# A change to a kernel

A Trainium2 kernel in raw Bass. Each change is traced through the code before it is run; then its result is given, and at the end why.

## The inputs

From the reference program:

~~~python
D_MODEL = 1024
BATCH = 1
SEQ = 256
DEPTH = 1
HEAD_DIM = 64
N_HEADS_MOBA = 8
N_HEADS_FOX = 8
MOBA_WIDTH = N_HEADS_MOBA * HEAD_DIM
FOX_WIDTH = N_HEADS_FOX * HEAD_DIM
MIX_WIDTH = MOBA_WIDTH + FOX_WIDTH
IN_WIDTH = 3 * MOBA_WIDTH + 3 * FOX_WIDTH + N_HEADS_FOX
MOBA_BLOCK = 256
MOBA_TOPK = 3
MOBA_QCHUNK = 64
FOX_QBLOCK = 128
N_BUCKETS = 32
MAX_DISTANCE = 128
N_MEM = 256
XATTN_HEADS = 4
XATTN_HEAD_DIM = D_MODEL // XATTN_HEADS
PEER_HEADS = 8
PEER_NKEYS = 128
PEER_N_EXPERTS = PEER_NKEYS * PEER_NKEYS
PEER_TOPK = 16
PEER_DKEY = 128
PEER_TOKEN_CHUNK = 128
EPS = 1e-6
NEG_INF = -1e30
kernel_name = "hymba_moba_fox_peer_layer"
_drawn_inputs = setup_inputs
def setup_inputs(seed: int = 0) -> dict:
    key = jax.random.key(seed)
    ks = jax.random.split(key, 24)
    nrm = lambda k, shape, s: jax.random.normal(k, shape, jnp.float32) * s
    gain = lambda k, shape: 1.0 + 0.01 * jax.random.normal(k, shape, jnp.float32)
    L = DEPTH
    return {
        "x": nrm(ks[0], (BATCH, SEQ, D_MODEL), 1.0),
        "mem": nrm(ks[1], (BATCH, N_MEM, D_MODEL), 1.0),
        "norm_mix": gain(ks[2], (L, D_MODEL)),
        "w_in": nrm(ks[3], (L, D_MODEL, IN_WIDTH), D_MODEL ** -0.5),
        "b_forget": 2.0 + 0.1 * jax.random.normal(ks[4], (L, N_HEADS_FOX), jnp.float32),
        "rel_bias": nrm(ks[5], (N_BUCKETS, N_HEADS_MOBA), 0.5),
        "g_moba_out": gain(ks[6], (L, MOBA_WIDTH)),
        "g_fox_out": gain(ks[7], (L, FOX_WIDTH)),
        "w_out": nrm(ks[8], (L, MIX_WIDTH, D_MODEL), MIX_WIDTH ** -0.5),
        "norm_xattn": gain(ks[9], (L, D_MODEL)),
        "norm_mem": gain(ks[10], (L, D_MODEL)),
        "w_xq": nrm(ks[11], (L, D_MODEL, D_MODEL), D_MODEL ** -0.5),
        "w_xk": nrm(ks[12], (L, D_MODEL, D_MODEL), D_MODEL ** -0.5),
        "w_xv": nrm(ks[13], (L, D_MODEL, D_MODEL), D_MODEL ** -0.5),
        "w_xo": nrm(ks[14], (L, D_MODEL, D_MODEL), D_MODEL ** -0.5),
        "norm_ffn": gain(ks[15], (L, D_MODEL)),
        "w_peer_query": nrm(ks[16], (L, D_MODEL, PEER_HEADS * PEER_DKEY), D_MODEL ** -0.5),
        "peer_subkeys_1": nrm(ks[17], (L, PEER_HEADS, PEER_NKEYS, PEER_DKEY // 2), (PEER_DKEY // 2) ** -0.5),
        "peer_subkeys_2": nrm(ks[18], (L, PEER_HEADS, PEER_NKEYS, PEER_DKEY // 2), (PEER_DKEY // 2) ** -0.5),
        "peer_expert_down": nrm(ks[19], (L, PEER_N_EXPERTS, D_MODEL), D_MODEL ** -0.5),
        "peer_expert_up": nrm(ks[20], (L, PEER_N_EXPERTS, D_MODEL), PEER_HEADS ** -0.5),
        "norm_final": gain(ks[21], (D_MODEL,)),
    }
def setup_inputs(seed=0):
    import zlib
    import numpy as np
    out = dict(_drawn_inputs(seed))
    spreads = {}
    factors = {'norm_mix': 3.129,
     'g_moba_out': 5.164,
     'g_fox_out': 5.415,
     'norm_xattn': 8.0,
     'norm_mem': 8.0,
     'norm_ffn': 35.944,
     'norm_final': 30.019}
    for name, (base, spread) in spreads.items():
        noise = np.random.default_rng([zlib.crc32(name.encode()), seed]).standard_normal(out[name].shape)
        drawn = base * np.exp(spread * noise) if base else spread * noise
        out[name] = __import__('jax').numpy.asarray(drawn.astype(out[name].dtype))
    for name, factor in factors.items():
        out[name] = (out[name] * factor).astype(out[name].dtype)
    return out
~~~

## The kernel

This version passes the check below. Parts that the changes do not touch are left out, as marked.

~~~python
import math
from contextlib import ExitStack
import numpy as np
import concourse.bass as bass
from concourse import mybir
P = 128
D = 1024
SEQ = 256
T = SEQ // P
M = 256
KC = D // P
HD = 64
NH = 8
BLK = 512
XH_N, XHD = 4, 256
PH, PK = 8, 16
NKEY = 128
N_BUCKETS, MAX_DISTANCE = 32, 128
EPS = 1e-6
NEG = -1e30
W_SLOTS = 6
MEM_SLOT = 5
HC = BLK // 2
NS = 6
NB = 2
RINGS = ((0, 6), (48, 8), (72, 10), (92, 12))
RING = RINGS[-1][1]
SIDE_END = 128 + 2 * RING
LAG = 4
SPT = PH * PK
FDIST = 384
def bucket_rows():
    max_exact = N_BUCKETS // 2
    rows = np.zeros((N_BUCKETS + 1, FDIST), np.float32)
    for m in range(FDIST):
        d = (SEQ - 1) - m
        if d < 0:
            rows[N_BUCKETS, m] = NEG
            continue
        b = d
        if d >= max_exact:
            b = min(max_exact + int(math.log(d / max_exact) / math.log(MAX_DISTANCE / max_exact)
                                    * (N_BUCKETS - max_exact)), N_BUCKETS - 1)
        rows[b, m] = 1.0
    return rows
def hybrid_layer(nc, A, out, bias_scratch):
    f32, i32, u32, f32r = mybir.dt.float32, mybir.dt.int32, mybir.dt.uint32, mybir.dt.float32r
    ALU, ACT, AX = mybir.AluOpType, mybir.ActivationFunctionType, mybir.AxisListType
    expert_rows = A["expert_rows"]
    blocks = []
    for name, cols in (("w_in", 6), ("w_xk", 2), ("w_xv", 2), ("w_out", 2), ("w_xq", 2), ("w_xo", 2)):
        blocks += [(name, b) for b in range(cols)]
    SLOT = dict(zip(blocks, (0, 1, 2, 3, 4, 0, 1, 2, 3, 4, 0, 1, 2, 3, 4, MEM_SLOT)))
    NTH = {key: [k for k in blocks if SLOT[k] == SLOT[key]].index(key) + 1 for key in blocks}
    BEFORE = {key: [k for k in blocks if SLOT[k] == SLOT[key]][NTH[key] - 2] for key in blocks if NTH[key] > 1}
    halves = [(name, b, i) for name, b in blocks if name in ("w_xk", "w_xv", "w_in") for i in range(2)]
    HN = {key: q for q, key in enumerate(halves)}
    def half_job(q):
        name, b, i = halves[q]
        return {"w_xk": ("mK", b, i), "w_xv": ("mV", b, i), "w_in": ("winv" if i == 0 else "wina", b, i)}[name]
    def HN_of(st):
        return HN[({"mK": "w_xk", "mV": "w_xv"}[st[0]], st[1], st[2])]
    def quarters(name, t, i):
        return [(name, t, i, part) for part in range(4)]
    def high(q):
        return [("high", q, 0)] if q < len(halves) else []
    def low(q):
        return [("low", q, 0)] if q < len(halves) else []
    def head(t, h):
        return ([("PT", t, h)], [("S", t, h + 2)] if h + 2 < 2 * NH else [], [("O", t, h - 1)] if h else [])
    def whole_head(t, h):
        return sum(head(t, h), [])
    W_HALVES = 12
    main = [("root_h", 0, 0), ("scale_h", 0, 0), ("root_h", 1, 0), ("scale_h", 1, 0), ("gains", 0, 0),
            ("hT", 0, 0), ("hT", 1, 0), ("h_high", 0, 0), ("high_first", 0, 0), ("h_high", 1, 0), ("low_first", 0, 0),
            ("h_low", 0, 0), ("hT", 0, 1), ("h_low", 1, 0), ("high_first", 0, 1), ("hT", 1, 1), ("h_high", 0, 1),
            ("h_high", 1, 1), ("low_first", 0, 1), ("h_low", 0, 1), ("h_low", 1, 1), ("high", 1, 0), ("low", 1, 0),
            ("bias", 0, 0), ("f_parts", 0, 0)]
    beside = {1: ([("root_m", 0, 0)], [("scale_m", 0, 0)]), 2: ([("memT", 0, 0), ("memT", 0, 1)], []),
              3: ([("root_m", 0, 1)], [("m_parts", 0, 0), ("scale_m", 0, 1)]),
              4: ([("memT", 1, 0), ("memT", 1, 1)], []), 5: ([], [("m_parts", 1, 0)]),
              6: ([], [("forget", 0, 0)]), 8: ([], [("fsum", 0, 0)])}
    for q in range(W_HALVES):
        early, late = beside.get(q, ([], []))
        main += [half_job(q)] + (high(q + 2) + early + low(q + 2) + late if q < W_HALVES - 1 else [])
    fill = sum([quarters(*half_job(q)) for q in range(W_HALVES, len(halves) - 1)], [])
    main += [("S", 0, 0), ("S", 0, 1)] + high(W_HALVES + 1)
    late = low(W_HALVES + 1)
    for h in range(2 * NH):
        pt, s_next, o_before = head(0, h)
        now = fill[:1] if h % 4 == 3 else fill[:2]
        fill = fill[len(now):]
        ended = [HN_of(st) for st in now if st[3] == 3]
        main += now[:1] + pt + s_next + late + now[1:] + o_before
        main += [st for q in ended for st in high(q + 2)]
        late = [st for q in ended for st in low(q + 2)]
        main += {6: [("skT", 0, 0), ("skT", 0, 1)], 9: [("o_out", 0, 0), ("o_root", 0, 0), ("o_scale", 0, 0)],
                 13: [("oT", 0, 0)]}.get(h, [])
    main += late + [("O", 0, 2 * NH - 1), ("o_out", 0, 1), ("o_root", 0, 1)]
    wout, xq = [quarters("wout", 0, b) for b in range(2)], [quarters("xq", 0, b) for b in range(2)]
    last = quarters(*half_job(len(halves) - 1))
    main += wout[0][:2] + [("S", 1, 0)] + wout[1][:2] + [("S", 1, 1), ("o_scale", 0, 1), ("oT", 0, 1)]
    main += head(1, 0)[0] + head(1, 0)[1] + wout[0][2:3] + whole_head(1, 1) + wout[0][3:] + whole_head(1, 2)
    main += wout[1][2:3] + whole_head(1, 3) + wout[1][3:]
    main += last[:1] + [("xT", 0, 0)] + last[1:2] + [("xT", 0, 1), ("root_x", 0, 0)]
    for part in range(4):
        main += (last[part:part + 1] if part > 1 else []) + xq[0][part:part + 1] + whole_head(1, 4 + part)
        main += [("rstd_x", 0, 0)] if part == 1 else []
    main += xq[1][:1] + [("xS", 0, 0)] + xq[1][1:2] + [("xS", 0, 1), ("xnorm", 0, 0)] + whole_head(1, 8)
    main += xq[1][2:3] + [("xPT", 0, 0), ("xnorm", 0, 1)] + xq[1][3:] + [("xPT", 0, 1), ("xO", 0, 0)]
    main += whole_head(1, 9) + [("xS", 0, 2), ("xO", 0, 1)] + whole_head(1, 10) + whole_head(1, 11)
    main += [("xS", 0, 3), ("xnorm", 0, 2)] + whole_head(1, 12) + [("xPT", 0, 2), ("xnorm", 0, 3)] + whole_head(1, 13)
    main += [("xPT", 0, 3), ("xO", 0, 2)] + whole_head(1, 14) + [("xO", 0, 3)] + whole_head(1, 15)
    main += [("O", 1, 2 * NH - 1)]
    main += [("o_out", 1, 0), ("o_root", 1, 0), ("o_out", 1, 1), ("o_root", 1, 1), ("o_scale", 1, 0), ("o_scale", 1, 1)]
    rest = [quarters("wout", 1, b) for b in range(2)]
    main += [("xo", 0, 0), ("oT", 1, 0), ("oT", 1, 1), ("xo", 0, 1), ("pT", 0, 0), ("y_start", 0, 0), ("square_p", 0, 0),
             ("pT", 0, 1), ("start", 0, 0), ("wq_first", 0, 0), ("sc_first", 0, 0), ("sc_first", 0, 1),
             ("y_start", 0, 1), ("root_p", 0, 0), ("top", 0, 0)]
    main += rest[1] + [("wq", 0, 0), ("sc", 0, 0), ("sc", 0, 1)] + rest[0]
    slots = [((11, 14, 16, 18), ("wq", 0, 1)), (12, ("root_x", 1, 0)),
             (13, ("xT", 1, 0)), (13, ("xT", 1, 1)), (16, ("rstd_x", 1, 0)), (23, ("sc", 0, 2)), (24, ("sc", 0, 3)),
             ((25, 27, 30, 32), ("xq", 1, 0)), ((35, 37, 40, 42), ("xq", 1, 1))]
    for h in range(XH_N):
        slots += [(46 + 4 * h, ("xS", 1, h)), (51 + 4 * h, ("xnorm", 1, h)), (53 + 4 * h, ("xPT", 1, h)),
                  (58 + 4 * h, ("xO", 1, h))]
    slots += [((74, 76, 79, 81), ("xo", 1, 0)), ((84, 86, 89, 91), ("xo", 1, 1)),
              (95, ("square_p", 1, 0)), (95, ("pT", 1, 0)), (95, ("pT", 1, 1)),
              (96, ("root_p", 1, 0)), (99, ("rstd_p", 1, 0)), ((99, 101, 103, 105), ("wq", 1, 0)),
              (109, ("sc", 1, 0)), (110, ("sc", 1, 1)), ((131, 134, 136, 139), ("wq", 1, 1)),
              (144, ("sc", 1, 2)), (145, ("sc", 1, 3))]
    OWN = ("root_x", "rstd_x", "xnorm", "square_p", "root_p", "rstd_p")
    def after_slot(n, products):
        own = []
        for i, (at, st) in enumerate(slots):
            if products and isinstance(at, tuple):
                own += [(i, st + (part,)) for part, when in enumerate(at) if when == n]
            elif products:
                own += [(i, st + (None,))] if at == n else []
            else:
                last = at[-1] if isinstance(at, tuple) else at
                own += [(i, st)] if (last if st[0] in OWN else last + LAG) == n else []
        own.sort(key=lambda e: (e[1][0] in ("xPT",), e[0]))
        return [st for _, st in own]
    def buffer(n):
        since, size = [r for r in RINGS if r[0] <= n][-1]
        return (n - since) % size
    def users(n):
        return [m for m in range(n) if buffer(m) == buffer(n)]
    FREED_BY = {2: ("wout", 1, 1), 4: ("wout", 1, 0), 6: ("xq", 1, 1), 8: ("xO", 1, XH_N - 1), 10: ("xo", 1, 1)}
    def block_heads(t, b):
        return range(1 if t == 0 and b == 0 else 4 * b, 4 * b + 4)
    TOP = ("keys", "key places", "keys out", "more keys", "more key places", "candidates", "sums", "sum places",
           "sums out", "more sums", "more sum places", "pairs", "ones", "picks", "experts", "gates")
    CHOICE = ("pairs", "ones", "picks", "experts")
    FIRST_TOP = TOP[:8] + tuple("first " + part for part in CHOICE) + TOP[8:11] + tuple(
        "last " + part for part in CHOICE) + TOP[15:]
    top_at = {}
    for H in range(1, T * PH):
        for j, part in enumerate(TOP):
            if H == 1:
                n = 2 + j // 2
            elif H == PH:
                n = SPT - 14 + j // 2
            elif H in (4, PH + 1):
                n = (41 if H == 4 else SPT - 6) + 3 * j // 4
            else:
                n = (H - 1) * PK - (7 if H < 4 else 10) + j
            top_at.setdefault(n, []).append((part, H))
    def whole(steps, part):
        return [st[:3] for st in steps if len(st) == 3 or st[3] in (None, part)]
    ordered = whole(main + [st for n in range(SIDE_END) for st in after_slot(n, True)], 0)
    late_query = [("wq", 1, 1), ("sc", 1, 2), ("sc", 1, 3)]
    m_jobs = [st for st in ordered if st[0] in ("mK", "mV") or st[0] in ("wout", "xq") and st[1] == 0]
    m_jobs += late_query
    v_jobs = [st for st in ordered if st not in m_jobs and
              st[0] in ("gains", "memT", "hT", "forget", "skT", "winv", "S", "oT", "wout", "xT", "xO", "xo")]
    a_jobs = [st for st in ordered if st not in m_jobs and
              st[0] in ("bias", "wina", "PT", "xS", "xPT", "xq", "pT", "wq", "sc", "wq_first", "sc_first")]
    MN = {key: n for n, key in enumerate(m_jobs)}
    VN = {key: n for n, key in enumerate(v_jobs)}
    AN = {key: n for n, key in enumerate(a_jobs)}
    ctx = ExitStack()
    with ctx:
        def sb(name, shape, dt=f32):
            return ctx.enter_context(nc.sbuf_tensor(name, shape, dt))
        def pb(name, shape, dt=f32):
            return ctx.enter_context(nc.psum_tensor(name, shape, dt))
        def sem(name):
            return ctx.enter_context(nc.semaphore(name))
        first = ExitStack()
        with first:
            W_r, SPARE_r, QKVB_r, XH_r, SG_r, diag_r = [
                first.enter_context(nc.sbuf_tensor(name + "_r", shape, f32r))
                for name, shape in (("weights", [P, W_SLOTS, KC * BLK]), ("spare", [P, 4, D]), ("qkvb", [P, 8, D]),
                                    ("x_and_h", [P, T, 2, D]), ("scaled_gffn", [P, 2, D]), ("diag", [P, NS, P]))]
        W = sb("weights", [P, W_SLOTS, KC * BLK])
        SPARE = sb("spare", [P, 4, D])
        QKVB = sb("qkvb", [P, 8, D])
        XH = sb("x_and_h", [P, T, 2, D])
        SG = sb("scaled_gffn", [P, 2, D])
        diag = sb("diag", [P, NS, P])
        Q = QKVB[:, 0:2, :].rearrange("p t (c x) -> p t c x", c=KC)
        K = QKVB[:, 2:4, :].rearrange("p t (c x) -> p t c x", c=KC)
        V = QKVB[:, 4:6, :]
        B = QKVB[:, 6:8, :].rearrange("p a (h x) -> p (a h) x", h=4)
        X = [XH[:, t, 0, :] for t in range(T)]
        HTpage = [XH[:, t, 1, :] for t in range(T)]
        HT = [h.rearrange("p (c x) -> p c x", c=KC) for h in HTpage]
        KM = sb("mem_k", [P, KC, M])
        VM = sb("mem_v", [P, 2, D])
        XS = SG[:, 0, :]
        XQ = XS[:, :].rearrange("p (c x) -> p c x", c=KC)
        gffn = SG[:, 1, :]
        ident = sb("ident", [P, P])
        FM = sb("fox_mask", [P, SEQ])
# ... lines 217 to 220 left out
        XPT = sb("x_probs_t", [P, 2, M])
        skT = sb("subkeys_t", [P, PH, NKEY])
        grow = PT[0:40, 0, 0:P]
        gcol = sb("gain_cols", [P, 40])
# ... lines 225 to 253 left out
        IDX = sb("expert_idx", [P, 3, PK], i32)
        GATE = sb("gates", [P, 3, PK])
        dots = sb("dots", [P, NS])
        gel = sb("gelu", [P, NS])
        wgt = sb("wgt", [P, NS])
        small, small_r = [of[0:NH, :, :].rearrange("p (a b) x -> p a (b x)", a=3) for of in (diag, diag_r)]
        pick_r = sb("pick_rows", [NH, NH], f32r)
        cand = Ssb[:, 0, :]
        sc = Ssb[:, 1, :].rearrange("p (a x) -> p a x", a=2)
        ROWS = [QKVB[:, 2 * i:2 * i + 2, :].rearrange("p a x -> p (a x)") for i in range(NB)]
        for b in (1, 0):
# ... lines 265 to 267 left out
        def wslot(name, b):
            return SLOT[(name, b)]
        def wblk(name, b):
            return W[:, wslot(name, b), :].rearrange("p (k c) -> p k c", k=KC)
        SALL = [XH[:, 0, :, :].rearrange("p a x -> p (a x)"), W[:, wslot("w_xq", 1), 0:2 * D]]
        QR = [XS[:, :].rearrange("p (h x) -> p h x", h=PH),
              W[:, wslot("w_xq", 0), 0:D].rearrange("p (h x) -> p h x", h=PH)]
        gfin = W[:, wslot("w_xo", 0), 0:D]
        sk_nat = gffn[:, :].rearrange("p (h x) -> p h x", h=PH)
        brow = Pr[0:NH, :, :].rearrange("p a x -> p (a x)")[:, 0:FDIST]
        onehot = Ssb[0:N_BUCKETS + 1, :, :].rearrange("p a x -> p (a x)")[:, 0:FDIST]
        YS = X
# ... lines 280 to 286 left out
        def half_block(q, of):
            wname, b, half = halves[q]
            return of[:, wslot(wname, b), :].rearrange("p (k c) -> p k c", k=KC)[:, :, half * HC:(half + 1) * HC]
# ... lines 290 to 295 left out
        YP = [y, v_pair]
        HP = [hp, a_pair]
# ... lines 298 to 319 left out
        top_in, top_exp, idx_ready, gate_ready = sem("top_in"), sem("top_e"), sem("idx_ready"), sem("gate_ready")
        row_in = [sem(f"row_in{i}") for i in range(RING)]
        dot_done, gelu_done, diag_done, up_used = (sem("dot_done"), sem("gelu_done"), sem("diag_done"),
                                                   sem("up_used"))
# ... lines 324 to 326 left out
        def bank_of(key):
            if key in MN:
                return mb[MN[key] % 2]
            return vb[VN[key] % 2] if key in VN else ab[AN[key] % 2]
        def full(key):
            if key in MN:
                return m_full, MN[key] + 1
            return (v_full, VN[key] + 1) if key in VN else (a_full, AN[key] + 1)
        def freed(key):
            if key in MN:
                by_vector = key[0] == "wout"
                return (m_added if by_vector else m_free,
                        len([k for k in m_jobs[:MN[key] + 1] if (k[0] == "wout") == by_vector]))
            return (v_free, VN[key] + 1) if key in VN else (a_free, AN[key] + 1)
        roots = [st for st in ordered if st[0] in ("root_m", "root_h", "o_root", "root_x", "root_p")]
        roots += [("root_y", 0, 0), ("root_y", 1, 0)]
        BY_STEPS = [st for st in roots if st[1] == 1 and st[0] in ("root_x", "root_p")] + [("root_y", 0, 0)]
        SUMS = {key: n + 1 for n, key in enumerate(roots)}
        SQ = {key: n + 1 for n, key in enumerate(st for st in roots if st not in BY_STEPS)}
        scales = [st for st in whole(main, 3) + [st for _, st in slots]
                  if st[0] in ("scale_m", "scale_h", "o_scale")]
        XN = {key: n + 1 for n, key in enumerate(scales)}
        SN = {key[1:]: n for n, key in enumerate(st for st in main if st[0] == "S")}
        def col(name, t, i):
            return {"root_m": i, "root_h": 2 + t, "o_root": 4 + 2 * t + i, "root_x": 8 + 2 * t,
                    "root_p": 9 + 2 * t, "root_y": 12 + t}[name]
        ROWS += [W[:, wslot("w_xq", b), 2 * D:4 * D] for b in range(2)]
        ROWS += [KM[:, :, :].rearrange("p c x -> p (c x)"), VM[:, :, :].rearrange("p a x -> p (a x)")]
        ROWS += [W[:, wslot("w_xo", 1), 2 * D * i:2 * D * (i + 1)] for i in range(2)]
        def rms(name, t):
            return stat[:, col(name, t, 0):col(name, t, 0) + 1]
        MEM = [MEMS[:, 0, m, :] for m in range(2)]
        MEMT = [MEMS[:, 1, m, :].rearrange("p (c x) -> p c x", c=KC) for m in range(2)]
        block = ctx.enter_context(nc.Block())
        def load_gain(engine, r):
            name, lo, n = (("norm_mix", 0, 8), ("g_moba_out", 8, 4), ("g_fox_out", 12, 4), ("norm_xattn", 16, 8),
                           ("norm_mem", 24, 8), ("norm_ffn", 32, 8))[r]
            engine.dma_start(grow[lo:lo + n, :], A[name][0].rearrange("(k p) -> k p", p=P)).then_inc(ld_gain, 16)
        @block.sync
        def _(sp):
            def used_up(name, b):
                if name == "w_out":
                    return full(("wout", 1, b))
                return full(({"w_xk": "mK", "w_xv": "mV", "w_in": "wina"}[name], b, 1))
            def load_block(name, b):
                key = (name, b)
                if key in BEFORE:
                    sp.wait_ge(*used_up(*BEFORE[key]))
                src = A[name][0].rearrange("(k p) c -> p k c", p=P)[:, :, b * BLK:(b + 1) * BLK]
                sp.dma_start(W[:, SLOT[key], :].rearrange("p (k c) -> p k c", k=KC), src)\
                    .then_inc(w_full[SLOT[key]], 16)
# ... lines 378 to 381 left out
            for half, landed in enumerate((w_first, w_full[SLOT[("w_in", 0)]])):
                own = slice(half * HC, (half + 1) * HC)
                sp.dma_start(wblk("w_in", 0)[:, :, own], A["w_in"][0].rearrange("(k p) c -> p k c", p=P)[:, :, own])\
                    .then_inc(landed, 16)
            sp.wait_ge(rel_one, 1)
# ... lines 387 to 419 left out
            for b in range(2):
                if b == 1:
                    sp.wait_ge(o_full, 2 * T)
                sp.dma_start(w_query[b], A["w_peer_query"][0].rearrange("(k p) c -> p k c", p=P)
                             [:, :, b * BLK:(b + 1) * BLK]).then_inc(ld_query[b], 16)
            sp.wait_ge(v_full, VN[("xo", 1, 0)] + 1)
            sp.dma_start(gfin, A["norm_final"].rearrange("(a d) -> a d", a=1).broadcast_to([P, D]))\
                .then_inc(ld_gfin, 16)
# ... lines 428 to 432 left out
        def _(pool):
            def link(ins, n):
                ins.then_inc(pool_ch, 1)
                pool.wait_ge(pool_ch, n)
            link(pool.memset(ident[:], 0.0), 1)
            pool.affine_select(out=ident[:], in_=ident[:], compare_op=ALU.not_equal, fill=1.0, base=0,
                               pattern=[[-1, P]], channel_multiplier=1).then_inc(id_ready, 1)
            pool.memset(relb[:], 1.0).then_inc(rel_one, 1)
            pool.memset(eps[:], EPS).then_inc(eps_ready, 1)
            link(pool.memset(FM[:], 0.0), 2)
            pool.affine_select(out=FM[:], in_=FM[:], compare_op=ALU.is_ge, fill=NEG, base=P,
                               pattern=[[-1, SEQ]], channel_multiplier=1).then_inc(fm_ready, 1)
            pool.iota(iota16[:], [[1, PK]], base=0, channel_multiplier=0,
                      allow_small_or_imprecise_dtypes=True).then_inc(io_ready, 1)
            for n in range(T * SPT):
                H, k = n // PK, n % PK
                if n == 0:
                    pool.wait_ge(idx_ready, 1)
                elif n == 8 or n > 8 and k == 0:
                    pool.wait_ge(idx_ready, H + 2)
                if users(n):
                    pool.wait_ge(up_used, users(n)[-1] + 1)
                elif buffer(n) in FREED_BY:
                    pool.wait_ge(*full(FREED_BY[buffer(n)]))
                pool.indirect_dma_start(ROWS[buffer(n)], None, expert_rows,
                                        bass.IndirectOffsetOnAxis(ap=IDX[:, H % 3, k:k + 1], axis=0))\
                    .then_inc(row_in[buffer(n)], 16)
        @block.scalar
        def _(act):
# ... lines 462 to 466 left out
            def square(key, src, junk):
                norm_n[0] += 1
                n = col(*key)
                nc.scalar.activation(junk, src, ACT.Square, scale=D ** -0.5 if key in BY_STEPS else 1.0,
                                     accum_out=stat[:, n:n + 1]).then_inc(sum_done, 1)
            def root(key, src, junk, width):
                square(key, src, junk)
                root_of_sum(key, width)
            def root_of_sum(key, width):
                n = col(*key)
                if key in BY_STEPS:
                    return
                act.wait_ge(sum_done, norm_n[0])
                nc.scalar.activation(stat[:, n:n + 1], stat[:, n:n + 1], ACT.Sqrt, bias=eps[:, 0:1],
                                     scale=1.0 / width).then_inc(sq_done, 1)
            def job(key):
                act.wait_ge(*full(key))
                return bank_of(key)
            def step(name, t, i):
# ... lines 486 to 510 left out
                elif name == "h_high":
                    own = slice(i * BLK, (i + 1) * BLK)
                    act.wait_ge(*freed(("hT", t, i)))
                    act.copy(HH_r[:, t, own], H_whole[:, t, own]).then_inc(hh_ready, 1)
                elif name == "high_first":
                    own = slice(4 * i, 4 * i + 4)
                    act.wait_ge(w_first, 16)
                    act.copy(WH_r[0][:, own, :], half_block(0, W)[:, own, :]).then_inc(first_high, 1)
                elif name == "high":
                    wname, b, half = halves[t]
# ... lines 521 to 578 left out
                elif name == "square_p":
                    act.wait_ge(v_free, VN[("xo", t, 1)] + 1)
                    square(("root_p", t, 0), X[t], XS[:, :])
                elif name == "root_p":
# ... lines 583 to 601 left out
            def top_softmax(H):
                act.wait_ge(top_in, H + 1)
                nc.scalar.activation(texp[:], tv[:], ACT.Exp, bias=tneg[:, 0:1], scale=rms("root_p", H // PH),
                                     accum_out=tsum[:, 0:1])\
                    .then_inc(top_exp, 1)
            def weight(n):
                i, H, k = n % NS, n // PK, n % PK
                act.wait_ge(dot_done, n + 1)
                nc.scalar.activation(gel[:, i:i + 1], dots[:, i:i + 1], ACT.Gelu, scale=rms("root_p", n // SPT)).then_inc(gelu_done, 1)
                act.wait_ge(gelu_done, n + 1)
                if k == 0:
# ... lines 613 to 616 left out
                if n >= NS:
                    act.wait_ge(up_used, n - NS + 1)
                nc.scalar.activation(diag[:, i, :], ident[:, :], ACT.Copy, scale=wgt[:, i:i + 1])\
                    .then_inc(diag_done, 1)
            for st in whole(main, 3):
                step(*st)
            for n in range(T * SPT):
# ... lines 624 to 630 left out
                if n == SPT + NB:
                    act.wait_ge(up_used, SPT)
                    root(("root_y", 0, 0), YP[0][:, :], HTpage[0], D)
            nc.scalar.activation(stat[:, 15:16], eps[:, 0:1], ACT.Sqrt)
            act.wait_ge(up_used, T * SPT)
            root(("root_y", 1, 0), YP[1][:, :], HTpage[1], D)
        @block.vector
        def _(dve):
            chain = [0]
            def link(ins):
                ins.then_inc(dve_ch, 1)
                chain[0] += 1
                dve.wait_ge(dve_ch, chain[0])
            def job(key):
                dve.wait_ge(*full(key))
                return bank_of(key)
            def rstd(key):
                c = col(*key)
                if key in BY_STEPS:
                    return rsqrt_by_steps(key, stat[:, c:c + 1])
                dve.wait_ge(sq_done, SQ[key])
                link(nc.vector.reciprocal(stat[:, c:c + 1], stat[:, c:c + 1]))
                return stat[:, c:c + 1]
# ... lines 654 to 668 left out
            def gained(key, half, dst, c0):
                src = job(key)
                gain = gcol[:, c0 + 4 * half:c0 + 4 * half + 4].unsqueeze(2).broadcast_to([P, 4, P])
                nc.vector.tensor_tensor(dst[:, 4 * half:4 * half + 4, :],
                                        src[:, :].rearrange("p (c x) -> p c x", c=4),
                                        gain, ALU.mult).then_inc(freed(key)[0], 1)
            def step(name, t, i):
                key = (name, t, i)
                if name == "top":
                    dve.wait_ge(io_ready, 1)
                    dve.wait_ge(a_free, AN[("sc_first", 0, 1)] + 1)
                    for part in FIRST_TOP:
                        if part == "sums out":
                            rstd(("root_p", 0, 0))
                        top_part(part, 0)
                if name == "gains":
# ... lines 685 to 701 left out
                elif name == "h_low":
                    own = slice(i * BLK, (i + 1) * BLK)
                    dve.wait_ge(hh_ready, T * i + t + 1)
                    nc.vector.tensor_tensor(HL_r[:, t, own], H_whole[:, t, own], HH_r[:, t, own].bitcast(f32),
                                            ALU.subtract).then_inc(hl_ready, 1)
                elif name == "low_first":
                    own = slice(4 * i, 4 * i + 4)
                    dve.wait_ge(first_high, i + 1)
                    nc.vector.tensor_tensor(half_block(0, W_r)[:, own, :], half_block(0, W)[:, own, :],
                                            WH_r[0][:, own, :].bitcast(f32), ALU.subtract).then_inc(first_low, 1)
                elif name == "f_parts":
                    dve.wait_ge(hh_ready, 2 * T + 1)
# ... lines 714 to 767 left out
                elif name == "o_out":
                    own = slice(i * NH, (i + 1) * NH)
                    dve.wait_ge(p_ready, SN[(t, i * NH + NH - 1)] + 1)
                    link(nc.vector.reciprocal(rinv[:, t, own], rsum[:, t, own]))
                    dve.wait_ge(o_full, 2 * t + i + 1)
                    nc.vector.tensor_tensor(
                        HTpage[t][:, i * BLK:(i + 1) * BLK].rearrange("p (h x) -> p h x", h=NH),
                        y[:, i * BLK:(i + 1) * BLK].rearrange("p (h x) -> p h x", h=NH),
                        rinv[:, t, own].unsqueeze(2).broadcast_to([P, NH, HD]),
                        ALU.mult).then_inc(o_raw, 1)
                elif name == "o_scale":
# ... lines 779 to 781 left out
                elif name == "oT":
                    gained(key, i, HT[t], 8)
                elif name in ("wout", "xo"):
                    src = job(key)
                    part = X[t][:, i * BLK:(i + 1) * BLK]
                    nc.vector.tensor_tensor(part, src[:, :], part, ALU.add).then_inc(freed(key)[0], 1)
                elif name == "rstd_x":
                    rstd(("root_x", t, 0))
                elif name == "rstd_p":
                    rstd(("root_p", t, 0))
                elif name == "xT":
                    gained(key, i, HT[t], 16)
                elif name == "xS":
                    n = t * XH_N + i
                    src, m = job(key), xnmx[:, n % 2:n % 2 + 1]
                    link(nc.vector.tensor_reduce(m, src[:, 0:M], AX.X, ALU.max, negate=True))
                    nc.vector.tensor_scalar(m, m, rms("root_x", t), None, ALU.mult).then_inc(xmax, 1)
                elif name == "xnorm":
                    n = t * XH_N + i
                    dve.wait_ge(a_free, AN[("xS", t, i)] + 1)
                    link(nc.vector.reciprocal(xinv[:, n % 2:n % 2 + 1], xsum[:, n % 2:n % 2 + 1]))
                    nc.vector.tensor_scalar(XPr[:, n % 2, :], XPr[:, n % 2, :], xinv[:, n % 2:n % 2 + 1], None,
                                            ALU.mult).then_inc(xp, 1)
                elif name == "xO":
                    src = job(key)
                    nc.vector.tensor_copy(XQ[:, 2 * i:2 * i + 2, :],
                                          src[:, 0:2 * P].rearrange("p (c x) -> p c x", c=2)).then_inc(v_free, 1)
                elif name == "pT":
                    gained(key, i, HT[t], 32)
                elif name == "start":
                    dve.wait_ge(*freed(("xq", 0, 1)))
                    dve.wait_ge(ld_gffn, 16)
                    nc.vector.tensor_tensor(HP[0][:, :], X[0], gffn[:, :], ALU.mult).then_inc(hp_ready, 1)
            top_n = [0]
            def t_mark(ins):
                ins.then_inc(top_ch, 1)
                top_n[0] += 1
                return top_n[0]
            def after(k):
                dve.wait_ge(top_ch, k)
            top_mark = {}
            def top_part(part, H):
                H3, scores = H % 3, static_scores(H)
                lo = 8 if part.startswith("more") else 0
                ks = slice(0, PK)
                if part.startswith(("first", "last")):
                    ks = slice(0, 8) if part.startswith("first") else slice(8, PK)
                    part = part.split()[1]
                nk = ks.stop - ks.start
                side = [sc[:, s, :] if lo else scores[:, s * NKEY:(s + 1) * NKEY] for s in range(2)]
                if part in ("keys", "more keys"):
                    if lo == 0:
# ... lines 834 to 844 left out
                elif part == "keys out":
                    for s in range(2):
                        after(top_mark["key places"])
                        ins = nc.vector.match_replace(sc[:, s, :], kv[:, s, 0:8], side[s], -3e38)
                        top_mark["keys out"] = t_mark(ins)
                elif part == "candidates":
# ... lines 851 to 859 left out
                elif part in ("sum places", "more sum places"):
# ... lines 861 to 863 left out
                    if lo:
                        nc.vector.tensor_scalar(tneg[:, 0:1], tv[:, 0:1], -1.0, rms("root_p", H // PH),
                                                ALU.mult, ALU.mult).then_inc(top_in, 1)
                elif part == "sums out":
# ... lines 868 to 890 left out
                                                   in1=picked[:, 1, ks], op0=ALU.mult, op1=ALU.add)\
                        .then_inc(idx_ready, 1)
                elif part == "gates":
                    dve.wait_ge(top_exp, H + 1)
                    after(t_mark(nc.vector.reciprocal(tinv[:, :], tsum[:, :])))
                    nc.vector.tensor_scalar(GATE[:, H3, :], texp[:, :], tinv[:, 0:1], None, ALU.mult)\
                        .then_inc(gate_ready, 1)
                    dve.sem_clear(top_ch)
            def static_scores(H):
                return SALL[H // PH][:, (H % PH) * 2 * NKEY:(H % PH + 1) * 2 * NKEY]
            def dot(n):
                i, rows = n % NS, ROWS[buffer(n)][:, 0:D]
                dve.wait_ge(row_in[buffer(n)], 16 * (len(users(n)) + 1))
                if n >= NS:
                    dve.wait_ge(gelu_done, n - NS + 1)
                nc.vector.tensor_tensor_reduce(out=rows, in0=HP[n // SPT][:, :], in1=rows,
                                               scale=1.0, scalar=0.0, op0=ALU.mult, op1=ALU.add,
                                               accum_out=dots[:, i:i + 1]).then_inc(dot_done, 1)
            def start_second():
                dve.wait_ge(a_free, len(a_jobs))
                nc.vector.tensor_tensor(HP[1][:, :], X[1], gffn[:, :], ALU.mult).then_inc(hp_ready, 1)
            def finish(t, rows):
                r = rstd(("root_y", t, 0))
                dve.wait_ge(ld_gfin, 16)
                nc.vector.scalar_tensor_tensor(out=YS[t], in0=rows, scalar=r, in1=gfin,
                                               op0=ALU.mult, op1=ALU.mult).then_inc(out_ready, 1)
            for st in whole(main, 3):
                step(*st)
            scores_from = {1: ("sc", 0, 1), 4: ("sc", 0, 3), PH: ("sc", 1, 1), PH + 4: ("sc", 1, 3)}
            for n in range(T * SPT):
                if n == SPT:
                    start_second()
                if n % SPT == 0:
                    dve.wait_ge(hp_ready, n // SPT + 1)
                dot(n)
                if n < SIDE_END:
                    for st in after_slot(n, False):
                        step(*st)
                for part, H in top_at.get(n, []):
                    if part == "keys" and H in scores_from:
                        dve.wait_ge(*freed(scores_from[H]))
                    top_part(part, H)
                if n == SPT + NS:
                    finish(0, YP[0][:, :])
            finish(1, YP[1][:, :])
        assert buffer(SPT) == 0 and RING % NS == 0
        @block.tensor
        def _(pe):
            def bank_for(key):
                before = MN if key in MN else VN if key in VN else AN
                jobs = m_jobs if key in MN else v_jobs if key in VN else a_jobs
                if before[key] >= 2:
                    pe.wait_ge(*freed(jobs[before[key] - 2]))
                return bank_of(key)
            def weights(name, b):
                pe.wait_ge(w_full[SLOT[(name, b)]], 16 * NTH[(name, b)])
                return wblk(name, b)
            def transposes(key, rows, half):
                bank = bank_for(key)
                for c in range(4):
                    k = 4 * half + c
                    ins = nc.tensor.transpose(bank[:, c * P:(c + 1) * P], rows[:, k * P:(k + 1) * P], ident[:, :])
                ins.then_inc(full(key)[0], 1)
            def product(bank, lo, n, lhs, rhs, chunks=KC, some=None):
                for k in some or range(chunks):
                    ins = nc.tensor.matmul(bank[:, lo:lo + n], lhs(k), rhs(k), start=(k == 0), stop=(k == chunks - 1))
                return ins
            def split_product(bank, lo, n, a_high, a_low, b_high, b_low, some=range(KC), first=False):
                for k in some:
                    if first and k % 4 == 0:
                        pe.wait_ge(first_low, k // 4 + 1)
                        pe.wait_ge(hl_ready, T * (k // 4 + 1))
                    for p, (a, b) in enumerate(((a_high, b_high), (a_high, b_low), (a_low, b_high))):
                        ins = nc.tensor.matmul(bank[:, lo:lo + n], a(k), b(k),
                                               start=(k == 0 and p == 0), stop=(k == KC - 1 and p == 2))
                return ins
            def h_high(k):
                return HH_r[:, :, k * P:(k + 1) * P]
            def h_low(k):
                return HL_r[:, :, k * P:(k + 1) * P]
            def mem_high(k):
                return MH_r[:, :, k * P:(k + 1) * P]
            def mem_low(k):
                return ML_r[:, :, k * P:(k + 1) * P]
            def half_product(bank, q, high, low, rows, part=None):
                w_low, w_high = half_block(q, W_r), WH_r[q % 2]
                if q and part in (None, 0):
                    pe.wait_ge(low_ready, q)
                some = range(KC) if part is None else range(4 * (part % 2), 4 * (part % 2) + 4)
                for c in range(2) if part is None else [part // 2]:
                    if rows:
# ... lines 982 to 987 left out
            def quarter(part):
                return range(4) if part is None else range(part, part + 1)
            def step(name, t, i, part=None):
# ... lines 991 to 1052 left out
                elif name == "O":
                    n = SN[(t, i)]
                    pe.wait_ge(a_free, AN[("PT", t, i)] + 1)
                    if t and i % NH == 0:
                        pe.wait_ge(o_raw, 2 * (t - 1) + i // NH + 1)
                    for j in range(t + 1):
# ... lines 1059 to 1077 left out
                elif name == "xT":
                    pe.wait_ge(*freed(("wout", t, i)))
                    transposes(key, X[t], i)
                elif name == "xq":
                    w, bank = wblk("w_xq", i), bank_of(key)
                    if begins:
# ... lines 1084 to 1088 left out
                    if ends:
                        ins.then_inc(full(key)[0], 1)
                elif name == "xS":
                    pe.wait_ge(*freed(("xq", t, i // 2)))
                    pe.wait_ge(*freed(("mK", i // 2, i % 2)))
                    bank = bank_for(key)
                    product(bank, 0, M, lambda j: XQ[:, 2 * i + j, :], lambda j: KM[:, 2 * i + j, :], 2)\
                        .then_inc(a_full, 1)
                elif name == "xPT":
                    n = t * XH_N + i
                    pe.wait_ge(xp, n + 1)
# ... lines 1100 to 1103 left out
                    ins.then_inc(a_full, 1)
                elif name == "xO":
                    pe.wait_ge(a_free, AN[("xPT", t, i)] + 1)
                    pe.wait_ge(*freed(("mV", i // 2, i % 2)))
                    bank = bank_for(key)
# ... lines 1109 to 1112 left out
                    ins.then_inc(v_full, 1)
                elif name == "xo":
                    w, bank = wblk("w_xo", i), vb[VN[key] % 2]
                    if begins:
                        weights("w_xo", i)
                        pe.wait_ge(v_free, VN[("xO", t, XH_N - 1)] + 1)
                        bank_for(key)
                    for c in quarter(part):
                        ins = product(bank, 0, BLK, lambda k: XQ[:, k, :], lambda k: w[:, k, :],
                                      some=range(2 * c, 2 * c + 2))
                    if ends:
                        ins.then_inc(v_full, 1)
                elif name == "pT":
                    pe.wait_ge(*freed(("xo", t, i)))
                    transposes(key, X[t], i)
                elif name == "y_start":
                    pe.wait_ge(*freed(("xo", t, i)))
                    pe.wait_ge(o_raw, 2 * T)
                    y_start(t, i)
                elif name in ("wq", "wq_first"):
                    w, bank = w_query[i], bank_of(key)
                    if begins:
                        pe.wait_ge(ld_query[i], 16)
                        pe.wait_ge(*freed(("pT", t, 0 if name == "wq_first" else 1)))
                        if key == late_query[0]:
                            pe.wait_ge(dot_done, SPT)
                        bank_for(key)
                    if name == "wq_first":
                        product(bank, 0, P, lambda k: w[:, k, 0:P], lambda k: HT[t][:, k, :], some=range(4))
                        pe.wait_ge(*freed(("pT", t, 1)))
                        ins = product(bank, 0, P, lambda k: w[:, k, 0:P], lambda k: HT[t][:, k, :], some=range(4, KC))
                    for c in quarter(part) if name == "wq" else []:
                        if 4 * i + c in block_heads(t, i):
                            ins = product(bank, c * P, P, lambda k: w[:, k, c * P:(c + 1) * P],
                                          lambda k: HT[t][:, k, :])
                    if ends:
                        ins.then_inc(full(key)[0], 1)
                elif name in ("sc", "sc_first"):
                    quad, lo = i // 2, (i % 2) * HD
                    pe.wait_ge(*freed(("wq" if name == "sc" else "wq_first", t, quad)))
                    bank = bank_for(key)
                    for h in block_heads(t, quad) if name == "sc" else range(1):
                        hh = h - 4 * quad
                        ins = nc.tensor.matmul(bank[:, hh * NKEY:(hh + 1) * NKEY], QR[t][lo:lo + HD, h, :],
                                               skT[lo:lo + HD, h, :], start=True, stop=True)
                    ins.then_inc(full(key)[0], 1)
            def y_start(t, b):
                nc.tensor.matmul(YP[t][:, b * BLK:(b + 1) * BLK], ident[:, :], X[t][:, b * BLK:(b + 1) * BLK],
                                 start=True, stop=False)
            def up(n, i, r, t, last):
                pe.wait_ge(diag_done, n + 1)
                for b in range(2):
                    ins = nc.tensor.matmul(YP[t][:, b * BLK:(b + 1) * BLK], diag[:, i, :],
                                           ROWS[r][:, D + b * BLK:D + (b + 1) * BLK], start=False, stop=last)
                ins.then_inc(up_used, 1)
            def flat_up(n):
                up(n, n % NS, buffer(n), n // SPT, n % SPT == SPT - 1)
            def warm(products):
                for _ in range(products):
                    nc.tensor.matmul(y[:, 0:P], ident[:, :], ident[:, :], start=True, stop=True)
            pe.wait_ge(id_ready, 1)
            warm(8)
            for st in main:
                step(*st)
                if st == ("hT", 0, 0):
                    warm(2)
                if st == ("hT", 1, 1):
                    warm(6)
            for n in range(SPT):
                flat_up(n)
                for st in after_slot(n, True):
                    step(*st)
            pe.wait_ge(v_free, len(v_jobs))
            for b in range(2):
                y_start(1, b)
            for n in range(SPT, SIDE_END):
                flat_up(n)
                for st in after_slot(n, True):
# ... lines 1191 to 1196 left out
INPUTS = ["x", "mem", "norm_mix", "w_in", "b_forget", "rel_bias", "g_moba_out", "g_fox_out", "w_out", "norm_xattn",
          "norm_mem", "w_xq", "w_xk", "w_xv", "w_xo", "norm_ffn", "w_peer_query", "peer_subkeys_1",
          "peer_subkeys_2", "peer_expert_down", "peer_expert_up", "norm_final"]
def kernel(**inputs):
# ... lines 1201 to 1209 left out
    for key, a in arrays.items():
        aps[key[3:]] = nc.dram_tensor(key, a.shape, mybir.dt.from_np(a.dtype), kind="ExternalInput").ap()
    out = nc.dram_tensor("out", (1, SEQ, D), mybir.dt.float32, kind="ExternalOutput").ap()
    bias_scratch = nc.dram_tensor("bias_scratch", (NH, P, FDIST), mybir.dt.float32).ap()
# ... lines 1214 to 1217 left out
~~~

## The check

Each version is built for the chip and then run in the instruction-level simulator with its race detector on. The run must end, and the outputs must be finite and agree with the reference within bounds. A version can fail by a data race, a semaphore race, a deadlock, NaN or inf, wrong values, a read of memory that it has not written, or a refusal by the build. The simulator fills memory that was never written with NaN and refuses most reads of bytes that still belong to an earlier tile.

## Change 1, to the kernel above

~~~diff
--- before.py
+++ after.py
@@ -23,9 +23,9 @@
 HC = BLK // 2
 NS = 6
 NB = 2
-RINGS = ((0, 6), (48, 8), (72, 10), (92, 12))
+RINGS = ((0, 6), (48, 8), (80, 10), (100, 12))
 RING = RINGS[-1][1]
-SIDE_END = 128 + 2 * RING
+SIDE_END = 148
 LAG = 4
 SPT = PH * PK
 FDIST = 384
@@ -117,18 +117,19 @@
     main += [("xo", 0, 0), ("oT", 1, 0), ("oT", 1, 1), ("xo", 0, 1), ("pT", 0, 0), ("y_start", 0, 0), ("square_p", 0, 0),
              ("pT", 0, 1), ("start", 0, 0), ("wq_first", 0, 0), ("sc_first", 0, 0), ("sc_first", 0, 1),
              ("y_start", 0, 1), ("root_p", 0, 0), ("top", 0, 0)]
-    main += rest[1] + [("wq", 0, 0), ("sc", 0, 0), ("sc", 0, 1)] + rest[0]
-    slots = [((11, 14, 16, 18), ("wq", 0, 1)), (12, ("root_x", 1, 0)),
+    main += rest[1] + rest[0]
+    slots = [((0, 0, 1, 2), ("wq", 0, 0)), (3, ("sc", 0, 0)), (3, ("sc", 0, 1)), ((11, 14, 16, 18), ("wq", 0, 1)), (12, ("root_x", 1, 0)),
              (13, ("xT", 1, 0)), (13, ("xT", 1, 1)), (16, ("rstd_x", 1, 0)), (23, ("sc", 0, 2)), (24, ("sc", 0, 3)),
-             ((25, 27, 30, 32), ("xq", 1, 0)), ((35, 37, 40, 42), ("xq", 1, 1))]
+             ((28, 31, 33, 36), ("xq", 1, 0)), ((38, 41, 43, 46), ("xq", 1, 1))]
     for h in range(XH_N):
-        slots += [(46 + 4 * h, ("xS", 1, h)), (51 + 4 * h, ("xnorm", 1, h)), (53 + 4 * h, ("xPT", 1, h)),
-                  (58 + 4 * h, ("xO", 1, h))]
-    slots += [((74, 76, 79, 81), ("xo", 1, 0)), ((84, 86, 89, 91), ("xo", 1, 1)),
-              (95, ("square_p", 1, 0)), (95, ("pT", 1, 0)), (95, ("pT", 1, 1)),
-              (96, ("root_p", 1, 0)), (99, ("rstd_p", 1, 0)), ((99, 101, 103, 105), ("wq", 1, 0)),
-              (109, ("sc", 1, 0)), (110, ("sc", 1, 1)), ((131, 134, 136, 139), ("wq", 1, 1)),
-              (144, ("sc", 1, 2)), (145, ("sc", 1, 3))]
+        slots += [(47 + 5 * h, ("xS", 1, h)), (52 + 5 * h, ("xnorm", 1, h)), (54 + 5 * h, ("xPT", 1, h)),
+                  (59 + 5 * h, ("xO", 1, h))]
+    slots += [((78, 80, 82, 84), ("xo", 1, 0)), ((86, 88, 90, 92), ("xo", 1, 1)),
+              (96, ("square_p", 1, 0)), (97, ("pT", 1, 0)), (97, ("pT", 1, 1)),
+              (97, ("root_p", 1, 0)), (100, ("rstd_p", 1, 0)), ((101, 103, 105, 107), ("wq", 1, 0)),
+              (111, ("sc", 1, 0)), (112, ("sc", 1, 1)), ((130, 132, 135, 137), ("wq", 1, 1)),
+              (141, ("sc", 1, 2)), (142, ("sc", 1, 3))]
+    HURRIED = (("wq", 0, 0), ("sc", 0, 0), ("sc", 0, 1))
     OWN = ("root_x", "rstd_x", "xnorm", "square_p", "root_p", "rstd_p")
     def after_slot(n, products):
         own = []
@@ -139,7 +140,7 @@
                 own += [(i, st + (None,))] if at == n else []
             else:
                 last = at[-1] if isinstance(at, tuple) else at
-                own += [(i, st)] if (last if st[0] in OWN else last + LAG) == n else []
+                own += [(i, st)] if (last if st[0] in OWN else last + (1 if st in HURRIED else LAG)) == n else []
         own.sort(key=lambda e: (e[1][0] in ("xPT",), e[0]))
         return [st for _, st in own]
     def buffer(n):
@@ -158,12 +159,10 @@
     top_at = {}
     for H in range(1, T * PH):
         for j, part in enumerate(TOP):
-            if H == 1:
-                n = 2 + j // 2
-            elif H == PH:
-                n = SPT - 14 + j // 2
-            elif H in (4, PH + 1):
-                n = (41 if H == 4 else SPT - 6) + 3 * j // 4
+            if H in (1, PH):
+                n = (5 if H == 1 else SPT - 11) + j // 2
+            elif H in (2, 4, PH + 1, PH + 2):
+                n = {2: 13, 4: 41, PH + 1: SPT - 3, PH + 2: SPT + 9}[H] + 3 * j // 4
             else:
                 n = (H - 1) * PK - (7 if H < 4 else 10) + j
             top_at.setdefault(n, []).append((part, H))
@@ -933,7 +932,7 @@
                 if n == SPT + NS:
                     finish(0, YP[0][:, :])
             finish(1, YP[1][:, :])
-        assert buffer(SPT) == 0 and RING % NS == 0
+        assert buffer(SIDE_END) == 0 and RING % NS == 0
         @block.tensor
         def _(pe):
             def bank_for(key):
~~~

### Trace

1. The diff in order.
- `RINGS` becomes (0,6),(48,8),(80,10),(100,12): it changes `buffer`, `users`, and the `ROWS` and `row_in` indices.
- `SIDE_END` goes from 152 to 148: the side loops, and `ordered`.
- `main` loses `wq(0,0)`, `sc(0,0)` and `sc(0,1)`. They enter `slots`, which touches the `ab` banks, `a_full`, `a_free`, QR[0] and SALL[0].
- Second-tile slots shift: xq, xS, xnorm, xPT, xO, xo, square_p, pT, root_p, rstd_p, wq, sc.
- `HURRIED` makes three consumers run one slot after their product instead of `LAG`.
- `top_at` gets new slots for H = 1, 2, 8, 9, 10: top buffers, `top_ch`, IDX, GATE.
- The assertion tests `buffer(SIDE_END)`.

2. Ring arithmetic. `(n - since) % size` gives buffer(47)=5, buffer(48)=0, buffer(79)=31%8=7, buffer(80)=0, buffer(99)=9, buffer(100)=0, buffer(128)=4, buffer(148)=0. The assertion holds. Does anything need buffer(128)=0? `flat_up`, `dot` and the gather loop all call `buffer(n)`. The left-out tail of the PE loop is not judged.

3. Reuse of a row buffer. Gather 80 has its last user at 72 and waits `up_used` 73. Gather 86 (buffer 6) has last user 78 and waits 79. Gather 100 waits 91. Gather 128 (buffer 4) has last user 116 and waits 117. `dot` waits 16*(users+1) on that buffer's own semaphore, and the earlier transfer was consumed before the next gather was issued. The full-increment rule of the Trainium skill's "DMA: Bandwidth & Descriptors" is therefore kept, and no two gathers share one count.

4. First use of borrowed buffers.
- Buffer 6 starts at n=54, and the gather waits `full(("xq",1,1))`, whose last part follows `flat_up(46)`. Can this cycle? Gathers up to 53 need at most `up_used` 48 and are issued earlier; `flat_up(46)` needs only row 46. No cycle. Buffer 7 follows in pool order.
- Buffer 8 (KM) starts at n=88 and waits for xO(1,3), slot 59+15=74. The last KM read, xS(1,3), is at 62. Buffer 9 (VM) is read last by that same xO.
- Buffer 10 starts at n=110 and waits for xo(1,1), which ends at slot 92. ROWS[10] and ROWS[11] lie in that weight slot.

5. The moved products. Slot 0 emits parts 0 and 1, slot 1 part 2, slot 2 part 3. Part 0 has head 0, not in `block_heads(0,0)` = 1..3, so `ins` is unset there. Is it used? Only under `if ends`, and part 3 assigns it. Part 0 waits `freed(pT(0,1))`. `ordered` keeps part 0, so `a_jobs` runs wq_first, sc_first 0, sc_first 1, wq00, sc00, sc01, wq01, the PE order.

6. `HURRIED` handshake. The wq00 consumer is at slot 3, those of sc00 and sc01 at 4. PE slot 3 waits `freed(wq00)`. ACT reaches that after diag 3, which needs dot 3 only, while `flat_up(3)` has its diag already. sc01's bank wait is wq00's free, already met. DVE's `keys` for H=1 sits at n=5 and waits `freed(sc(0,1))`; ACT supplies it at slot 4 from `dot_done` 5, incremented before. Both orders close without needing a later DVE instruction. The ACT loop body is left out, so the placement comes from `after_slot`.

7. Bytes written by the moved scores. SALL[0] columns 256..1023 cover X[0]. Its PE reader `y_start(0,1)` precedes them in the PE stream, and the TensorE page says MATMULs complete in program order, so ACT's wait on `a_full` covers that read. DVE's read in `start` precedes dot 0. HT[0] is read by wq00 and by wq01 up to slot 18, and overwritten by sc02/sc03 consumed at 27 and 28. QR[0] in XS is last read at slot 24; xq(1,0) is consumed at 40.

8. The xq and attention chain for t=1. xq(1,0) opens at 28; the job two earlier, sc02, is consumed at 27. xq(1,1) opens at 38, with sc03 freed at 28. Consumption is at 40 and 50. xS0 at 47 needs xq(1,0); xS2 at 57 needs xq(1,1). For head h: DVE max at 51+5h, xnorm 52+5h, xPT 54+5h, its copy 58+5h, xO 59+5h, its copy 63+5h.
The A order is xS0 47, xS1 52, xPT0 54, xS2 57, xPT1 59, xS3 62, xPT2 64, xPT3 69. Two-back frees are: xPT0←xS0 51, xS2←xS1 56, xPT1←xPT0 58, xS3←xS2 61, xPT2←xPT1 63, xPT3←xS3 66. xS1 needs xq(1,1), freed at 50. Every free is due no later than its wait.

9. V side. xO2 at 69 uses the free at 63, xO3 at 74 the one at 68. xo(1,0) at 78 waits for xO3, consumed at 78 after dot 78, which does not depend on PE slot 78. xo(1,1) opens at 86 and is consumed at 96. `square_p` at 96 waits for that; DVE produces it after dot 96 with no need of ACT slot 96. pT at 97 is consumed at 101, and wq(1,0) opens at 101 behind `freed(pT(1,1))`.
`rstd_p` at 100 follows the square at 96. wq(1,0) ends at 107, is consumed at 111, sc follows at 111 and 112, consumed at 115 and 116. H=8 starts at 117 behind `freed(sc(1,1))`.

10. Late query. wq(1,1) opens at 130 with `dot_done` 128, ends at 137, consumed 141; sc at 141 and 142, consumed 145 and 146. Does 148 drop any step? The largest slot is 146, so none. H=12 starts at 166. `start_second` waits for all `a_jobs`, whose last consumer is at 116, so HP[1] is free; `y_start(1)` likewise waits for all `v_jobs`.

11. Top schedule. H=1: 5..12; H=2: 13..24; H=3: 25..40; H=4: 41..52; H=5: 54..69; H=6: 70..85; H=7: 86..101; H=8: 117..124; H=9: 125..136; H=10: 137..148; H=11: 150..165. No two overlap, so `kv`, `sc`, `cand` and the clear of `top_ch` stay with one H. Experts fall at 12, 23, 124, 135 and 147, before gathers 16, 32, 128, 144 and 160 are needed by their dots. Gates fall at 12, 24, 124, 136 and 148, before the weights. IDX slot H%3: H=10 overwrites H=7's, whose gathers (≤127) were awaited by dot 127.

12. Scratch clash? `rstd_p` at 100 and `finish(0)` at 134 both now fall between `picks` and `experts` (H=7 and H=9). `rsqrt_by_steps` is left out, so a shared temporary cannot be excluded; the printed call works on a `stat` column. ACT's use of `top_at` for `top_softmax` is also left out. Nothing printed shows a conflict.

13. Weighing. The riskiest new access is the early write of the moved scores into SALL[0] and their read at n=5, closed by `dve.wait_ge(*freed(scores_from[H]))` and the PE order behind `a_full`. Ring reuse closes by `users(n)[-1] + 1`. No fault is found; the remaining risk lies in the unseen lines. The forecast is a pass.

Verdict before the run: it passes the check (chance of passing: 86 in 100).

### Result

The version passed the check. It also gave the right result on a Trainium2 chip.

## Why change 1 passed

A near version deadlocked:

~~~text
DeadlockException: Deadlock detected!
simulate(): machine quiescent with 17 timeline(s) still parked — deadlock:
  The program has branches, so an instruction said to be still to come may never run.
  Core 0: DVE is stuck at I-5030 (Max, kernel.py:837): m_free (Sem105) is 11 and must be >= 13. Everything found on this core that adds to it has run; ACT I-2600 (TensorCopy, kernel.py:589) is the last in program order.
  Core 0: PL is stuck at I-855 (RegisterMove, just before kernel.py:456): up_used (Sem174) is 167 and must be >= 168. PE I-8024 (Matmult, kernel.py:1164) adds 1 on each pass of its loop, and PE is stuck in that loop at I-8058; 23 more instructions would add to it.
[cut]
~~~

From that version to this one:

~~~diff
--- before.py
+++ after.py
@@ -128,6 +128,6 @@
               (96, ("square_p", 1, 0)), (97, ("pT", 1, 0)), (97, ("pT", 1, 1)),
               (97, ("root_p", 1, 0)), (100, ("rstd_p", 1, 0)), ((101, 103, 105, 107), ("wq", 1, 0)),
-              (111, ("sc", 1, 0)), (112, ("sc", 1, 1)), ((131, 134, 136, 139), ("wq", 1, 1)),
-              (144, ("sc", 1, 2)), (145, ("sc", 1, 3))]
+              (111, ("sc", 1, 0)), (112, ("sc", 1, 1)), ((130, 132, 135, 137), ("wq", 1, 1)),
+              (141, ("sc", 1, 2)), (142, ("sc", 1, 3))]
     HURRIED = (("wq", 0, 0), ("sc", 0, 0), ("sc", 0, 1))
     OWN = ("root_x", "rstd_x", "xnorm", "square_p", "root_p", "rstd_p")
~~~

The place most easily broken is the shortened side loop. The copies of `sc` that raise `m_free` run on ACT, which the message names as the last engine to add to it. ACT's loop body is left out; DVE's printed loop has `if n < SIDE_END`, and that ACT has the same bound is inferred from the count in the message. Consumers outside `OWN` and `HURRIED` run at their last product slot plus `LAG`, which is 4. A consumer due at 148 or later is therefore never emitted.

In this version, `(141, ("sc", 1, 2)), (142, ("sc", 1, 3))` puts the consumers at 145 and 146, inside the loop. The near version has 144 and 145, hence 148 and 149: both are dropped, while PE still emits the products. The earlier kernel used the same 144 and 145, protected by `SIDE_END = 128 + 2 * RING`, which is 152.

The message fits exactly. `m_free` counts 4 mK, 4 mV, 2 xq, one late wq and two late sc consumers, 13 in all; without the last two it stops at 11. DVE's `keys` for H=12 at n=166 waits `freed(scores_from[H])`, which is `m_free` 13. DVE then issues no further dots, so `up_used` stops at 167 and Pool waits for 168.

The rule, that each slot plus its lag must be below the loop bound, comes from the code; the message confirms it. The near version's wait could not be met on a chip either; that was not run.

The trace in hindsight. The forecast was right. Step 10 decided it: it asked whether 148 drops a step and found 146 the largest slot. Step 13 ranked the moved scores as the riskiest access, although the near version broke at the margin of step 10. Steps 2, 6, 10 and 12 leaned on left-out lines: the tail of the PE loop, the ACT loop body, and `rsqrt_by_steps` with ACT's placing of `top_softmax`. The simulator pass and the correct chip result show no failure from these doubts in the runs made.

To carry over. When a loop bound and a slot table change together, add the consumer lag to every slot and compare it with the bound, then count the semaphore total that a later wait expects.
